# A change to a kernel

A Trainium2 kernel in raw Bass. Each change is traced through the code before it is run; then its result is given, and at the end why.

## The inputs

From the reference program:

~~~python
D_MODEL = 2048
BATCH = 1
SEQ = 256
DEPTH = 1
DEC_BATCH = 1
DEC_SEQ = 64
PAST_LEN = 256
CHUNK = 64
M_HEADS = 8
M_DK = 128
M_DV = 128
F_BIAS = 3.0
A_HEADS = 8
A_KV = 2
A_DH = 128
I_HEADS = 8
I_DH = 64
TOPK_MAX = 256
Q_BLOCK = 128
N_MEM = 256
C_HEADS = 4
C_DH = 256
N_BRANCH = 3
BRANCH_W = 1024
D_FF = 5632
CONV_W = 3
ROPE_THETA = 500000.0
ROPE_FRAC = 4
EPS = 1e-6
NEG = -1e30
IN_SPLITS = (M_HEADS * M_DK, M_HEADS * M_DK, M_HEADS * M_DV, M_HEADS * M_DV, M_HEADS, M_HEADS,
             A_HEADS * A_DH, A_KV * A_DH, A_KV * A_DH, I_HEADS * I_DH, I_DH, I_HEADS,
             C_HEADS * C_DH, N_BRANCH * D_MODEL)
IN_WIDTH = sum(IN_SPLITS)
kernel_name = "hybrid_mlstm_dsa_memxattn_convffn_step"
_drawn_inputs = setup_inputs
def setup_inputs(seed: int = 0) -> dict:
    key = jax.random.key(seed)
    ks = jax.random.split(key, 28)
    f32 = jnp.float32
    def nrm(k, shape, scale=1.0):
        return jax.random.normal(k, shape, f32) * scale
    F2 = 2 * D_FF
    return {
        "x_prompt": nrm(ks[0], (BATCH, SEQ, D_MODEL)),
        "x_sample": nrm(ks[1], (DEC_BATCH, DEC_SEQ, D_MODEL)),
        "mem_prompt": nrm(ks[2], (BATCH, N_MEM, D_MODEL)),
        "cache_dsa_k": nrm(ks[3], (DEPTH, DEC_BATCH, PAST_LEN, A_KV, A_DH)),
        "cache_dsa_v": nrm(ks[4], (DEPTH, DEC_BATCH, PAST_LEN, A_KV, A_DH)),
        "cache_dsa_kidx": nrm(ks[5], (DEPTH, DEC_BATCH, PAST_LEN, I_DH)),
        "state_mlstm_C": nrm(ks[6], (DEPTH, DEC_BATCH, M_HEADS, M_DV, M_DK), M_DK ** -0.5),
        "state_mlstm_n": nrm(ks[7], (DEPTH, DEC_BATCH, M_HEADS, M_DK), M_DK ** -0.5),
        "state_mlstm_m": nrm(ks[8], (DEPTH, DEC_BATCH, M_HEADS)),
        "state_ffn_conv": nrm(ks[9], (DEPTH, DEC_BATCH, CONV_W - 1, F2)),
        "cache_mem_k": nrm(ks[10], (DEPTH, DEC_BATCH, N_MEM, C_HEADS, C_DH)),
        "cache_mem_v": nrm(ks[11], (DEPTH, DEC_BATCH, N_MEM, C_HEADS, C_DH)),
        "g_mix": 1.0 + nrm(ks[12], (DEPTH, D_MODEL), 0.05),
        "w_in": nrm(ks[13], (DEPTH, D_MODEL, IN_WIDTH), D_MODEL ** -0.5),
        "b_igate": nrm(ks[14], (DEPTH, M_HEADS), 0.1),
        "b_fgate": F_BIAS + nrm(ks[15], (DEPTH, M_HEADS), 0.5),
        "w_branch": nrm(ks[16], (DEPTH, N_BRANCH, BRANCH_W, D_MODEL), BRANCH_W ** -0.5),
        "w_out": nrm(ks[17], (DEPTH, D_MODEL, D_MODEL), D_MODEL ** -0.5),
        "g_mem": 1.0 + nrm(ks[18], (DEPTH, D_MODEL), 0.05),
        "w_mem_kv": nrm(ks[19], (DEPTH, D_MODEL, 2 * C_HEADS * C_DH), D_MODEL ** -0.5),
        "g_ffn": 1.0 + nrm(ks[20], (DEPTH, D_MODEL), 0.05),
        "w_up": nrm(ks[21], (DEPTH, D_MODEL, F2), D_MODEL ** -0.5),
        "conv_w": nrm(ks[22], (DEPTH, CONV_W, F2), CONV_W ** -0.5),
        "conv_b": nrm(ks[23], (DEPTH, F2), 0.02),
        "w_down": nrm(ks[24], (DEPTH, D_FF, D_MODEL), D_FF ** -0.5),
        "g_final": 1.0 + nrm(ks[25], (D_MODEL,), 0.05),
    }
def setup_inputs(seed=0):
    import zlib
    import numpy as np
    out = dict(_drawn_inputs(seed))
    spreads = {}
    factors = {'conv_b': 4.487}
    for name, (base, spread) in spreads.items():
        noise = np.random.default_rng([zlib.crc32(name.encode()), seed]).standard_normal(out[name].shape)
        drawn = base * np.exp(spread * noise) if base else spread * noise
        out[name] = __import__('jax').numpy.asarray(drawn.astype(out[name].dtype))
    for name, factor in factors.items():
        out[name] = (out[name] * factor).astype(out[name].dtype)
    return out
~~~

## The kernel

This version passes the check below. Parts that the changes do not touch are left out, as marked.

~~~python
from contextlib import ExitStack, contextmanager
import numpy as np
import concourse.bass as bass
from concourse import mybir
F32 = mybir.dt.float32
F32R = mybir.dt.float32r
ACT = mybir.ActivationFunctionType
ALU = mybir.AluOpType
AX = mybir.AxisListType
ds = bass.ds
P = 128
D = 2048
TP, TS = 256, 64
T = TP + TS
PAST = 256
SS = PAST + TS
CH = 64
NCH = T // CH
KT = D // P
# ... lines 20 to 25 left out
EPS = 1e-6
# ... lines 27 to 31 left out
O_AQ = O_IF + 16
O_AK = O_AQ + 1024
O_AV = O_AK + 256
O_IQ = O_AV + 256
O_IKW = O_IQ + 512
O_CQ = O_IKW + 72
O_G = O_CQ + 1024
WIN = O_G + 3 * D
RING = 4
UK = 8
LEAD = 2
U_C, T_C = 0, 0
U_B, T_B = U_C + CHD * 12, T_C + CHD * 3
U_A, T_A = U_B + 18, T_B + 9
U_Q, T_Q = U_A + MH * 8, T_A + MH * 4
U_G, T_G = U_Q + AH * 2, T_Q + AH
U_O, T_O = U_G + KT * 9, T_G + KT * 6
U_F, T_F = U_O + KT * 2, T_O + KT
UF_G, TF_G = GT * 4 + KT * 2, GT * 2 + KT
UNITS = U_F + GROUPS * UF_G
# ... lines 52 to 58 stand in the diff
BRANCHES = (0, 2, 1)
KV_UNITS = [u for n in range(4) for u in (("k", 0, n), ("v", 0, 2 * n), ("k", 1, n), ("v", 0, 2 * n + 1))]
KV_UNITS += [("k", 2, n) for n in range(4)] + [("v", 1, n) for n in range(8)] + [("k", 3, n) for n in range(4)]
KV_LAST = {(kind, h): j for j, (kind, h, n) in enumerate(KV_UNITS)}
U_CQ, T_CQ = len(KV_UNITS), CHD
MEM_SUM, MEM_ROW, X_SUM, X_ROW = 12, 14, 19, 21
WARM = 24
C_SLOTS = {2: (("scores", 0),), 3: (("probs", 0),), 4: (("values", 0), ("scores", 1)), 5: (("probs", 1),),
           6: (("values", 1), ("scores", 2)), 7: (("probs", 2),), 8: (("values", 2), ("scores", 3)), 9: (("probs", 3),),
           10: (("values", 3),)}
C_V_SPLITS = {2: 0, 3: 1, 5: 2, 7: 3}
C_TURNED = (0, 2, 5, 7, 10)
I_PROMPT, I_ADDED = (0, 2, 6, 8, 12), (0, 4, 10, 14, 20)
C_ID, C_ONE, C_TRI = 0, 128, 256
C_COS128, C_SIN128, C_COS64, C_SIN64 = (384 + n * T for n in range(4))
C_ADM = 384 + 4 * T
CW = C_ADM + KEYS
C_FIRST = 384
SWAP128 = [(n + 16) % 32 for n in range(32)]
SWAP64 = [(n + 8) % 16 if n < 16 else n for n in range(32)]
SHIFT8 = [n + 8 if n < 8 else n for n in range(32)]
def shape_tables():
# ... lines 81 to 86 left out
    for d, oc, os in ((128, C_COS128, C_SIN128), (64, C_COS64, C_SIN64)):
        r, half = d // 4, d // 8
        inv = np.float32(500000.0) ** (-np.arange(half, dtype=np.float32) * np.float32(2.0) / np.float32(r))
        ang = pos[:, None] * inv.astype(np.float32)[None, :]
        for p in range(P):
            q = p % d
            c[p, oc:oc + T] = np.cos(ang[:, q % half]) if q < r else 1.0
            sign = -1.0 if q < half else 1.0
            c[p, os:os + T] = sign * np.sin(ang[:, q % half]) if q < r else 0.0
# ... lines 96 to 99 left out
class Steps:
    def __init__(self, eng, sem):
        self.eng, self.sem, self.n, self.base = eng, sem, 0, 0
    def did(self, ins):
        ins.then_inc(self.sem, 1)
        self.n += 1
    def settle(self):
        self.eng.wait_ge(self.sem, self.base + self.n)
# ... lines 108 to 137 left out
def layer(nc, a, o):
    with ExitStack() as ctx:
# ... lines 140 to 142 left out
        R_XN = R_RING + 3 * RING * UK * P * 4
        R_BC = R_XN + 2 * KT * T * 4
        R_BA = R_BC + 2 * 8 * T * 4
# ... lines 146 to 201 left out
        cqs = wc("c_q_sample", [3, 2, TS])
# ... lines 203 to 261 left out
        qs = wp("q_sample", [2, 2, TS])
# ... lines 263 to 292 left out
        fnv = wf("ffn_norm_var", [3, T])
        hg = at("h_scaled", R_BA, [KT, TP])
        hgs = at("h_scaled_sample", R_BA + KT * TP * 4, [KT, TS])
        ytok = at("y_tokens", R_XN, [3, D])
        gates = nc.dram_tensor("gate_scratch", (MH, 2, XW), F32, kind="Internal").ap()
        psum = [ctx.enter_context(nc.psum_tensor(f"bank{n}", [P, 512], F32)) for n in range(8)]
        G, M = psum[0:2], psum[2:8]
        y_banks = M[0:5] + G
# ... lines 301 to 310 left out
        act_own, dve_own = sem("act_own"), sem("dve_own")
# ... lines 312 to 316 left out
        sums, variances, roots = sem("sums"), sem("variances"), sem("roots")
# ... lines 318 to 329 left out
        i_lg, i_relu, i_acc, i_key = (sem("i_" + n) for n in ("logits", "relu", "score", "sample_keys"))
        g_0, g_f8, g_l, g_a, g_X, g_xo, g_mo = (sem("g_" + n) for n in ("zeros", "f_rows", "ln", "ig_minus_b", "rows",
                                                                         "rows_out", "m_out"))
        a_dm, a_De, a_s0, a_vn, a_sd, a_tok, a_s1, a_dn, a_hn, a_hT, a_co, a_cn, a_ga, a_hi, a_lo, a_out = (
            sem("a_" + n) for n in ("masked", "decays", "scores", "v_tokens", "decayed", "values", "states", "denominators",
                                    "h_tokens", "h_turned", "C_prompt", "C_sample", "gated", "hi", "lo", "C_out"))
        g_e = sem("g_exp_minus_m")
        a_de, a_ds = [sem(f"a_rows_in{e}") for e in range(2)], sem("a_pair_in")
        a_tri = sem("a_pair_mask")
        q_pl, q_vh, q_vl = (sem("q_" + n) for n in ("pT_lo", "v_hi", "v_lo"))
        r_own, q_sw, q_rope, q_sc, q_nm, q_exp, q_pn, q_pt, q_pT, q_pv, q_hi, q_lo = (
            sem("q_" + n) for n in ("rotating", "swapped", "roped", "scores", "negmax", "exp", "probs",
                                    "transposes", "pT", "values", "hi", "lo"))
        m_sum, m_hi, m_lo = (sem("m_" + n) for n in ("sum", "hi", "lo"))
        f_us, f_ext, f_c0, f_conv, f_th, f_y, f_hi, f_lo, f_rms = (
            sem("f_" + n) for n in ("state", "ext", "tap2", "conv", "tanh", "y", "hi", "lo", "rms"))
        h_sq, h_sum, h_hi, h_lo, h_g, h_last = (sem("h_" + n) for n in ("square", "square_sum", "hi", "lo", "scaled", "last_tile"))
        y_T, y_act, y_dve, y_out, u_out = (
            sem(n) for n in ("y_transposed", "y_tokens_act", "y_tokens_dve", "y_out", "u_out"))
        KD = (UK, GT - UK)
# ... lines 350 to 360 stand in the diff
        def kv_stored(eng):
            eng.wait_ge(c_ko, 16 * CHD)
            eng.wait_ge(c_vo, 16 * CHD)
        block = ctx.enter_context(nc.Block())
        @block.sync
        def _(sp):
            def mem_chunk(n):
                sp.dma_start(memT[:, 4 * n:4 * n + 4, :].rearrange("p k t -> p (k t)"),
                             a["memT"][:, n * 4 * NMEM:(n + 1) * 4 * NMEM]).then_inc(mem_in[n], 16)
            def x_chunk(n):
                sp.dma_start(xT[:, 4 * n:4 * n + 4, :].rearrange("p k t -> p (k t)"),
                             a["xT"][:, n * 4 * T:(n + 1) * 4 * T]).then_inc(x_in[n], 16)
            def columns():
                sp.dma_start(ccols[:, :, :].rearrange("p j f -> p (j f)"), a["conv_cols"]).then_inc(rows_in, 16)
                sp.dma_start(mcol[0:MH, :], a["m_state_col"]).then_inc(rows_in, 16)
                sp.dma_start(gbias[0:MH, :], a["if_bias"]).then_inc(rows_in, 16)
            def identity():
                sp.dma_start(K[:, 0:C_FIRST], a["tables"][:, 0:C_FIRST]).then_inc(ident_in, 16)
            def tables():
                sp.dma_start(K[:, C_FIRST:CW], a["tables"][:, C_FIRST:CW]).then_inc(tables_in, 16)
            def load(pl, j, src, n=UK):
                sp.wait_ge(w_lo, pl.free(j))
                sp.sem_inc(sp_passed, 1)
                sp.dma_start(raw[:, pl.slot(j), 0:n, :].rearrange("p k c -> p (k c)"), src).then_inc(raw_in[pl.slot(j)], 16)
# ... lines 385 to 387 left out
            sp.dma_start(raw[:, pl.slot(0), :, :].rearrange("p k c -> p (k c)"), a["w_mem"][0]).then_inc(raw_in[pl.slot(0)], 16)
# ... lines 389 to 404 left out
            with sp.Fori(1, MH) as h:
# ... lines 406 to 408 left out
            with sp.Fori(0, AH // 2) as i:
# ... lines 410 to 412 left out
            with sp.Fori(0, KT // 4) as i:
# ... lines 414 to 416 left out
                        load_unit(pl, 9 * n + j, a["w_in"], i * 24 + (4 * CHD + 18 + 8 * MH + 2 * AH + 6 * n + j))
                    for m in range(3):
                        load_unit(pl, 9 * n + 6 + m, a["w_branch"], i * 12 + (3 * n + m))
            with sp.Fori(0, KT // 2) as i:
                pl = place(U_O, T_O, i, 4, 2)
                for j in range(4):
                    load_unit(pl, j, a["w_out"], i * 4 + j)
            for g in range(GROUPS):
                with sp.Fori(0, GT) as f:
                    pl = place(U_F + g * UF_G, T_F + g * TF_G, f, 4, 2)
                    for j in range(4):
                        load_unit(pl, j, a["w_up"], f * 4 + (4 * g * GT + j))
                pl = place(U_F + g * UF_G + 4 * GT, T_F + g * TF_G + 2 * GT)
                parts = ((0, UK * P), (UK * P, GT * P))
                for part, (c0, c1) in enumerate(parts):
                    for e in range(2):
                        load(pl, 2 * part + e, a["w_down"][g * KT + e][:, c0:c1], KD[part])
                with sp.Fori(1, KT // 2) as i:
                    pl = place(U_F + g * UF_G + 4 * GT, T_F + g * TF_G + 2 * GT, i, 4, 2)
                    for e in range(2):
# ... lines 437 to 443 stand in the diff
            sp.wait_ge(b_kio, 48)
# ... lines 445 to 451 stand in the diff
            pe.sem_inc(c_pv, 2)
            def multiply(pl, t, units, n, m=P, parts=None, each=None, c0=0, between=None):
                b = pl.bank(t)
                pe.wait_ge(bank_read[b], pl.bank_free(t))
                out = G[b][0:m, c0:n]
                for un, (j, hi, lo, k0, nk) in enumerate(units):
                    if un and parts is not None:
                        pe.wait_ge(*parts)
                    if un and between is not None:
                        between()
                    pe.wait_ge(w_lo, pl.through(j))
                    for k in range(nk):
                        if each is not None:
                            pe.wait_ge(*each(k0 + k))
                        h, l = whi[:, pl.slot(j), k, 0:m], wlo[:, pl.slot(j), k, 0:m]
                        pe.matmul(out, h, hi[:, k0 + k, c0:n], start=un == 0 and k == 0, stop=False)
                        pe.matmul(out, h, lo[:, k0 + k, c0:n], start=False, stop=False)
                        last = pe.matmul(out, l, hi[:, k0 + k, c0:n], start=False,
                                         stop=un == len(units) - 1 and k == nk - 1)
                    last.then_inc(w_used, 1)
            def tile_x(pl, t, j, each=None, c0=0):
                multiply(pl, t, [(j, xhi, xlo, 0, UK), (j + 1, xhi, xlo, UK, UK)], T, each=each, c0=c0)
            def k_unit(pl, head, j, un):
                h, l = v_units(whi, pl.slot(j)), v_units(wlo, pl.slot(j))
                for k in range(4):
                    k_ = 4 * un + k
                    if j == 0:
# ... lines 479 to 481 left out
                        for e in range(2):
                            out, c = K_BANKS[head][e], slice(e * P, e * P + P)
# ... lines 484 to 486 left out
                        for e in range(2):
                            out, c = K_BANKS[head][e], slice(e * P, e * P + P)
# ... lines 489 to 492 left out
                    for e in range(2):
                        c = slice(e * P, e * P + P)
# ... lines 495 to 505 left out
            def v_unit(pl, j, un):
                h, l = (w[:, pl.slot(j), :, :].rearrange("p (k four) c -> p k (four c)", four=4) for w in (whi, wlo))
                pe.wait_ge(w_hi, pl.split(j))
                for k in range(2):
                    k_ = 2 * un + k
                    for m in range(2):
                        tok = slice(m * P, m * P + P)
# ... lines 513 to 532 left out
            def c_scores(h):
                pe.wait_ge(c_kl, h + 1)
                pe.wait_ge(c_ql, 2 * h + 2)
                for t in range(2):
                    tok, out = slice(t * P, t * P + P), M[1][:, t * NMEM:(t + 1) * NMEM]
# ... lines 538 to 554 left out
            def c_values(h):
# ... lines 556 to 561 left out
                for d in range(2):
                    b = M[3 + d]
                    c = slice(d * P, d * P + P)
# ... lines 565 to 568 left out
                    for r in (1, 0) if h % 2 else ():
                        x = T - TS * r
                        for m in range(2):
                            last = mm(b[:, x:x + TS], cv[r][:, m, c], c_pTs[:, m, TS * r:TS * r + TS], m == 0, m == 1)
# ... lines 573 to 604 left out
            for t in range(9):
                tile_x(pl, t, 2 * t, c0=CH if 1 <= t < 5 else 0)
                for name, h in C_SLOTS.get(2 * CHD + t, ()):
                    stages[name](h)
                if t == 4:
# ... lines 610 to 612 left out
                    for u in range(3):
                        n = P if u < 2 else TS
# ... lines 615 to 688 left out
            for t in range(4):
                tile_x(pl, t, 2 * t)
                if t == 0:
# ... lines 692 to 696 left out
                    for j in range(2):
                        for u in range(2):
                            turn(M[0][:, u * 256 + j * P:u * 256 + j * P + P], vraw[:, j, u * P:u * P + P])
                        last = turn(M[1][0:TS, j * P:j * P + P], vraw[:, j, TP:T])
# ... lines 701 to 747 left out
            def q_values(i):
                j = i // 2
                v = slice(j * P, j * P + P)
# ... lines 751 to 754 left out
                for u, (out, r) in enumerate(((both, slice(0, TP)), (both[:, :, P:TP], slice(TP, KEYS)))):
# ... lines 756 to 815 left out
                    for e in range(2):
                        b = pl.bank(e)
                        if part == 0:
                            pe.wait_ge(bank_read[b], pl.bank_free(e))
                        elif e == 0:
                            pe.wait_ge(f_lo, GT * (g + 1) + 1)
                        j = 2 * part + e
                        pe.wait_ge(w_lo, pl.through(j))
                        for k in range(KD[part]):
                            h, l = whi[:, pl.slot(j), k, :], wlo[:, pl.slot(j), k, :]
                            y = part * KD[0] + k
                            pe.matmul(G[b][:, 0:T], h, yhi[:, y, :], start=part == 0 and k == 0, stop=False)
                            pe.matmul(G[b][:, 0:T], h, ylo[:, y, :], start=False, stop=False)
                            last = pe.matmul(G[b][:, 0:T], l, yhi[:, y, :], start=False,
                                             stop=part == 1 and k == KD[1] - 1)
                        last.then_inc(w_used, 1)
                with pe.Fori(1, KT // 2) as i:
                    pl = place(U_F + g * UF_G + 4 * GT, T_F + g * TF_G + 2 * GT, i, 4, 2)
                    for e in range(2):
                        multiply(pl, e, [(2 * e, yhi, ylo, 0, KD[0]), (2 * e + 1, yhi, ylo, KD[0], KD[1])], T)
# ... lines 836 to 849 stand in the diff
            pe.wait_ge(h_sum, 2 * KT + 1)
            for u in range(3):
                mm(M[5][:, u:u + 1], hacc[:, u * P:u * P + P], ones, u == 0, False)
            for u in range(3):
                pe.wait_ge(h_sq, 2 * KT + u)
                last = mm(M[5][:, u:u + 1], h2_all[:, u * P:u * P + P], ones, False, u == 2)
            last.then_inc(sums, 1)
            y_turns(0, len(Y_BATCHES))
        @block.scalar
        def _(act):
            act.dma_start(gcols[:, :, :].rearrange("p g k -> p (g k)"), a["gain_cols"]).then_inc(gains_in, 16)
            act.sem_inc(f_us, 1)
            act.sem_inc(bank_read[0], 1)
            act.sem_inc(bank_read[1], 1)
            def split(pl, *units):
                for j in units:
                    j += LEAD
                    act.wait_ge(raw_in[pl.slot(j)], pl.loads(j))
                    act.wait_ge(w_used, pl.free(j))
                    act.copy(whi[:, pl.slot(j), :, :], raw[:, pl.slot(j), :, :]).then_inc(w_hi, 1)
# ... lines 870 to 874 left out
            def root(done, n, v):
                act.wait_ge(variances, done)
                act.activation(v[:, 1, 0:n], v[:, 0, 0:n], ACT.Sqrt).then_inc(roots, 1)
            def mem_his(n):
                for k in (2 * n, 2 * n + 1):
                    act.activation(mhi[:, k, :], memT[:, k, :], ACT.Identity, scale=gcols[:, 1, k:k + 1]).then_inc(mm_hi, 1)
# ... lines 881 to 941 left out
            def c_his(h):
                for d in range(2):
                    act.wait_ge(c_pv, h * 2 + (d + 3))
                    if h % 2:
                        act.copy(bhi[2][:, h * 2 - 2 + d, TP:T], M[3 + d][:, T:T + TS])
                    n = T if h % 2 else TP
                    act.copy(bhi[2][:, h * 2 + d, 0:n], M[3 + d][:, 0:n]).then_inc(c_hi, 1)
            def v_tokens(p):
                act.wait_ge(t_inv, 1)
                act.wait_ge(w_used, pl.through(KV_LAST["v", p]))
                for m in range(2):
                    act.activation(mv[:, 2 * p:2 * p + 2, m, :], G[m][:, :].rearrange("p (h c) -> p h c", h=2), ACT.Identity,
                                   scale=mnv[:, m:m + 1]).then_inc(bank_read[m], 1)
            def v_done(p):
                for m in range(2):
                    act.wait_ge(bank_read[m], pl.bank_read(2 * p + m))
                act.sem_inc(c_mvn, 2)
            after = {0: (lambda: mem_squares(0),), 1: (lambda: mem_chunk(1),), 2: (lambda: mem_squares(1),),
                     4: (lambda: mem_chunk(2),), 6: (lambda: mem_squares(2),), 8: (lambda: mem_chunk(3),),
                     9: (lambda: mem_squares(3),), 12: (lambda: root(1, 2, nvar),), 16: (lambda: v_tokens(0),),
                     19: (lambda: root(2, 3, nvar),)}
# ... lines 963 to 998 left out
            for t in range(9):
# ... lines 1000 to 1010 left out
                if t == 0:
                    act.wait_ge(b_if, 1)
                    act.activation(g_i[0:MH, :], ifw[0:MH, :], ACT.Identity, bias=gbias[0:MH, 0:1])
                    act.wait_ge(g_f8, 1)
                    act.activation(g_f[0:MH, :], fsh[0:MH, :], ACT.Identity, bias=gbias[0:MH, 1:2]).then_inc(act_own, 1)
# ... lines 1016 to 1048 left out
            def a_tokens_scaled(h):
                act.wait_ge(a_dn, h + 1)
                for u in range(3 if h % 2 else 2):
                    last = act.activation(hn[:, u, :], M[4][:, u * (P + 1):u * (P + 1) + P], ACT.Identity, scale=den[:, 4 + u:5 + u])
# ... lines 1053 to 1065 left out
            def a_head(i, h, e, lo, stored):
                pl = head(i, e)
                for t in range(4):
                    split(pl, 2 * t, 2 * t + 1)
                    if t == 0:
# ... lines 1071 to 1077 left out
                        else:
# ... lines 1079 to 1082 left out
                            act.copy(vns[0:TS, :], M[1][0:TS, 0:256]).then_inc(b_v, 1)
# ... lines 1084 to 1106 left out
            def q_exps(i):
                act.wait_ge(q_nm, i + 1)
                for e in range(2):
                    for u, keys in enumerate((slice(0, P), slice(P, KEYS))):
# ... lines 1111 to 1179 left out
            def last_square():
                act.wait_ge(h_sum, 2 * KT + 1)
                for u in range(3):
                    act.wait_ge(h_last, u + 1)
                    t = slice(u * P, u * P + X_ROWS[u])
                    act.activation(h2[:, t], hT[:, KT - 1, t], ACT.Square).then_inc(h_sq, 1)
            for k0, k1, done in ((0, 2, hT_in), (2, KT, hT_rest)):
                act.dma_start(hT[:, k0:k1, :].rearrange("p k t -> p (k t)"), a["xT"][:, k0 * T:k1 * T]).then_inc(done, 16)
            with act.Fori(0, KT // 2) as i:
                pl = place(U_O, T_O, i, 4, 2)
                for e in range(2):
                    split(pl, 2 * e, 2 * e + 1)
                    square(pl, e, i * 2 + e, i * 2 + (e + 1))
                    act.activation(xhi[:, i * 2 + e, :], hT[:, i * 2 + e, :], ACT.Identity,
                                   scale=gcols[:, 2, ds(i * 2 + e, 1)]).then_inc(h_hi, 1)
            def conv_inputs(pl, e, pair, col):
# ... lines 1196 to 1198 left out
                act.activation(cbuf[:, e, 0:T + 2], ext[:, e, 2:E2], ACT.Identity, scale=ccols[:, 2, ds(col, 1)],
# ... lines 1200 to 1205 left out
            def up(g, f, first):
# ... lines 1207 to 1211 left out
                elif g == 0:
                    root(3, T, fnv)
# ... lines 1214 to 1218 left out
            def h_tail(pl, e, k, last=False):
# ... lines 1220 to 1223 left out
                act.activation(hg[:, k, :], hT[:, k, 0:TP], ACT.Identity, scale=gcols[:, 3, ds(k, 1)])
                act.activation(hgs[:, k, :], hT[:, k, TP:T], ACT.Identity, scale=gcols[:, 3, ds(k, 1)]).then_inc(h_g, 1)
            for g in range(GROUPS):
                up(g, 0, True)
                with act.Fori(1, GT) as f:
                    up(g, f, False)
                y_part(GT - 1, g * GT + (GT - 1))
                u0, t0 = U_F + g * UF_G + 4 * GT, T_F + g * TF_G + 2 * GT
                if g < GROUPS - 1:
                    with act.Fori(0, KT // 2) as i:
                        split(place(u0, t0, i, 4, 2), 0, 1, 2, 3)
            pl = place(u0, t0)
            split(pl, 0, 1, 2, 3)
            h_tail(pl, 0, 0)
            with act.Fori(1, KT // 2 - 1) as i:
                pl = place(u0, t0, i, 4, 2)
                split(pl, 0, 1)
                h_tail(place(u0 - 4, t0 - 2, i, 4, 2), 1, i * 2 - 1)
                split(pl, 2, 3)
                h_tail(pl, 0, i * 2)
            pl = place(UNITS - 4, T_END - 2)
            split(pl, 0, 1)
            h_tail(place(UNITS - 8, T_END - 4), 1, KT - 3)
            act.activation(fnv[:, 1, 8:9], fnv[:, 2, 8:9], ACT.Sqrt)
# ... lines 1248 to 1262 stand in the diff
            dve.memset(zeros[:, :, :].bitcast(F32), 0.0).then_inc(t_zero, 1)
            dve.sem_inc(w_lo, RING)
            dve.sem_inc(c_lo, 2)
            for s_ in (m_sum, m_lo, f_y, f_lo):
                dve.sem_inc(s_, 1)
            f32 = lambda ap: ap.bitcast(F32)
            def split(pl, *units):
                for j in units:
                    j += LEAD
                    dve.wait_ge(w_hi, pl.split(j))
                    dve.tensor_tensor(wlo[:, pl.slot(j), :, :], raw[:, pl.slot(j), :, :],
                                      f32(whi[:, pl.slot(j), :, :]), ALU.subtract).then_inc(w_lo, 1)
            def read_tile(pl, t, j, out, m=P, n=T):
                dve.wait_ge(w_used, pl.through(j))
                b = pl.bank(t)
                dve.tensor_copy(out, G[b][0:m, 0:n]).then_inc(bank_read[b], 1)
            def lo_part(out, x, hi, done):
                dve.tensor_tensor(out, x, f32(hi), ALU.subtract).then_inc(done, 1)
            def rms(which, n, total, v):
                dve.tensor_scalar(v[:, 0, 0:n], total, 1.0 / D, EPS, ALU.mult, ALU.add).then_inc(variances, 1)
                dve.wait_ge(roots, which + 1)
                own.did(dve.reciprocal(v[:, 2, 0:n], v[:, 1, 0:n]))
                own.settle()
                own.did(dve.scalar_tensor_tensor(v[:, 1, 0:n], v[:, 2, 0:n], -0.5, v[:, 2, 0:n], ALU.mult, ALU.mult))
                own.settle()
                own.did(dve.tensor_tensor(v[:, 1, 0:n], v[:, 1, 0:n], v[:, 0, 0:n], ALU.mult))
                own.settle()
                own.did(dve.scalar_tensor_tensor(v[:, 2, 0:n], v[:, 1, 0:n], 1.5, v[:, 2, 0:n], ALU.add, ALU.mult))
# ... lines 1291 to 1295 left out
            def square_part(n):
                dve.wait_ge(t_sq, n + 1)
                x = sq[:, n % 2, :, :].rearrange("p k t -> p (k t)")
                own.did(dve.tensor_tensor(x[:, 0:512], x[:, 0:512], x[:, 512:1024], ALU.add))
                own.settle()
                dve.tensor_tensor(sq_part[:, n, 0:NMEM], x[:, 0:NMEM], x[:, NMEM:512], ALU.add).then_inc(t_red, 1)
            def square_sum():
                dve.wait_ge(t_red, 4)
                own.did(dve.tensor_tensor(sq_part[:, 0:2, 0:NMEM], sq_part[:, 0:2, 0:NMEM], sq_part[:, 2:4, 0:NMEM], ALU.add))
                own.settle()
                dve.tensor_tensor(sq_sum[:, 0, 0:NMEM], sq_part[:, 0, 0:NMEM], sq_part[:, 1, 0:NMEM], ALU.add).then_inc(t_sum, 1)
            def inverse_columns(n, widths):
                cols = len(widths)
                dve.wait_ge(t_tot, n + 1)
                rms(n, cols, M[n][:, 0:cols], nvar)
                own.settle()
# ... lines 1312 to 1321 left out
            def inverse_row(n, out, width):
                dve.wait_ge(t_row, n + 1)
                own.did(dve.tensor_copy(out[:, :], M[n][:, 0:width]))
                own.settle()
                if n == 0:
                    dve.sem_inc(t_minv, 1)
            def k_features(h):
# ... lines 1329 to 1337 left out
                own.settle()
                for e in range(2):
                    own.did(dve.tensor_tensor(kf[:, h, e, :], kf[:, h, e, :], K_BANKS[h][e][:, 0:NMEM], ALU.add))
                own.settle()
# ... lines 1342 to 1356 left out
            for n in range(2):
                dve.wait_ge(w_hi if n else hi_first, 1)
                u = slice(4 * n, 4 * n + 4)
# ... lines 1360 to 1365 left out
            def c_softmax(h):
# ... lines 1367 to 1372 left out
                own.settle()
                dve.tensor_scalar(c_st[:, 1, 0:n], c_st[:, 0, 0:n], -1.0 / 16, None, ALU.mult).then_inc(c_nm, 1)
                dve.wait_ge(c_exp, h + 1)
                own.did(dve.reciprocal(c_st[:, 3, 0:n], c_st[:, 2, 0:n]))
                own.settle()
# ... lines 1378 to 1394 left out
            def c_q_lo(n):
# ... lines 1396 to 1402 left out
                dve.sem_inc(bank_read[b], 1)
            def c_los(h):
                for d in range(2):
                    dve.wait_ge(c_hi, h * 2 + (d + 1))
                    if h % 2:
                        k = h * 2 - 2 + d
                        dve.tensor_tensor(blo[2][:, k, TP:T], M[3 + d][:, T:T + TS], f32(bhi[2][:, k, TP:T]), ALU.subtract)
                    n = T if h % 2 else TP
                    lo_part(blo[2][:, h * 2 + d, 0:n], M[3 + d][:, 0:n], bhi[2][:, h * 2 + d, 0:n], c_lo)
            after = {0: (lambda: square_part(0),), 1: (lambda: mem_los(2), lambda: mem_los(3)), 2: (lambda: square_part(1),),
# ... lines 1413 to 1416 left out
                     19: (lambda: inverse_columns(1, (P, P, TS)),), 20: (lambda: k_features(2),),
# ... lines 1418 to 1437 left out
            def m_rows():
# ... lines 1439 to 1441 left out
                own.settle()
                own.did(dve.tensor_tensor_scan(mrow[0:MH, 0:TP], lf[0:MH, 0:TP], g_i[0:MH, 0:TP], 0.0, ALU.add, ALU.max))
                own.did(dve.tensor_tensor_scan(mrow[0:MH, TP:T], lf[0:MH, TP:T], g_i[0:MH, TP:T], mcol[0:MH, 0:1],
                                               ALU.add, ALU.max))
            parts = ((0, X_0, 0, TP), (1, X_0 + CH, CH, TP), (0, X_2, P, TP), (1, X_2 + CH, P + CH, TP), (0, X_4, TP, T))
            def b_rows():
                for half, x, t0, t1 in parts:
                    own.did(dve.tensor_tensor_scan(xr[0:MH, half, x:x + t1 - t0], lf[0:MH, t0:t1], zrow[0:MH, t0:t1],
                                                   0.0, ALU.add, ALU.add))
                own.settle()
            def a_rows():
                for half, x, t0, t1 in parts:
                    last = dve.tensor_tensor(arow[0:MH, t0:t0 + CH], g_i[0:MH, t0:t0 + CH], xr[0:MH, half, x:x + CH],
                                             ALU.subtract)
                own.did(last)
                dve.sem_inc(dve_passed, 1)
                own.settle()
                own.did(dve.tensor_copy(mrow[0:MH, T:T + CH], mrow[0:MH, TP:T]))
                own.did(dve.tensor_copy(arow[0:MH, T:T + CH], arow[0:MH, TP:T]))
                own.settle()
                dve.sem_inc(g_a, 1)
                for half in range(2):
                    own.did(dve.scalar_tensor_tensor(xr[0:MH, half, X_I:XW], xr[0:MH, 0, X_4:X_E], mcol[0:MH, 0:1],
                                                     mrow[0:MH, TP:T], ALU.add, ALU.subtract))
                own.settle()
            def x_rows():
                for half, x, t0, t1 in parts:
                    y = xr[0:MH, half, x:x + t1 - t0]
                    last = dve.tensor_tensor(y, y, mrow[0:MH, t0:t1], ALU.subtract)
                last.then_inc(g_X, 1)
            score = [msk[0:P, 0:P], msk[0:P, P:KEYS], msk[0:TS, KEYS:KEYS + SS]]
            both = msk[:, KEYS:KEYS + SS]
            def accs(n):
                for e in range(2):
                    h = 2 * n + e
                    dve.wait_ge(i_relu, I_PROMPT[n] + e + 1)
                    for u, keys in enumerate((slice(0, P), slice(P, KEYS))):
# ... lines 1479 to 1481 left out
                        else:
                            dve.wait_ge(i_acc, I_ADDED[n] + u + 1 if e else I_ADDED[n - 1] + u + 3)
                            dve.scalar_tensor_tensor(score[u], rlp[:, e, keys], w, score[u],
                                                     ALU.mult, ALU.add).then_inc(i_acc, 1)
                for e in range(2) if n % 2 else ():
# ... lines 1487 to 1491 left out
                    else:
                        dve.wait_ge(i_acc, I_ADDED[n] + 5 if e else I_ADDED[1] + 6)
                        dve.scalar_tensor_tensor(both, rls[:, e, :], w, both, ALU.mult, ALU.add).then_inc(i_acc, 1)
# ... lines 1495 to 1501 left out
            for t in range(9):
                split(pl, 2 * t, 2 * t + 1)
                b = pl.bank(t)
                if t == 0:
# ... lines 1506 to 1509 left out
                    own.settle()
                    dve.sem_inc(bank_read[b], 1)
                    dve.sem_inc(b_if, 1)
# ... lines 1513 to 1528 left out
                if t == 5:
# ... lines 1530 to 1532 left out
                    own.did(dve.tensor_scalar(iw[0:TS, 2, :], M[2][0:TS, 80:88], IH ** -0.5, None, ALU.mult))
                    own.did(dve.tensor_scalar(iw[TS:P, 2, 0:6], M[2][0:TS, 82:88], IH ** -0.5, None, ALU.mult))
                    own.settle()
                    dve.sem_inc(b_iw, 1)
# ... lines 1537 to 1553 left out
            def select(*us):
                for u in us:
                    own.did(dve.max(top8[0:P if u < 2 else TS, u, :], score[u]))
                own.settle()
                dve.sem_inc(dve_passed, 1)
                for u in us:
                    own.did(dve.match_replace(score[u], top8[0:P if u < 2 else TS, u, :], score[u], TAKEN))
                own.settle()
            def a_mask(i, e):
                tri = K[:, C_TRI:C_TRI + P]
                dve.wait_ge(a_de[e], i * 32 + 32)
                dve.tensor_tensor(DE[:, e, 0:P], DE[:, e, 0:P], tri, ALU.add)
                last = dve.tensor_tensor(DE[:, e, X_2:X_4], DE[:, e, X_2:X_4], tri, ALU.add)
                if e:
                    dve.wait_ge(a_pad, 1)
                    dve.wait_ge(a_ds, 96 * (i + 1))
                    last = dve.tensor_tensor(DEs[:, :], DEs[:, :], tri2[:, :], ALU.add)
                last.then_inc(a_dm, 1)
            def a_decay(h, e):
# ... lines 1573 to 1578 left out
                if e:
                    dve.tensor_tensor(SD[:, KEYS:KEYS + P], M[2][:, KEYS:KEYS + P], DEs[:, :], ALU.mult)
                    q = a_sample(h // 2, 0)
                    for n in range(2):
                        r = slice(n * CH, n * CH + CH)
# ... lines 1584 to 1586 left out
            def a_combine(h, e, stored):
# ... lines 1588 to 1592 left out
                own.settle()
                own.did(dve.tensor_tensor(den[:, 0:n], den[:, 0:n], d, ALU.max))
                own.settle()
                dve.reciprocal(den[:, 4:4 + n], den[:, 0:n]).then_inc(a_dn, 1)
                if e:
# ... lines 1598 to 1601 left out
                    for n in range(2):
                        last = dve.scalar_tensor_tensor(co[:, 1 + n, 0:P + 1], cs[:, n, 0:P + 1], DEi[:, n, CH - 1:CH],
                                                        M[3][:, (n + 1) * (P + 1):(n + 2) * (P + 1)], ALU.mult, ALU.add)
                    last.then_inc(a_cn, 1)
            def a_gated(h, e):
                dve.wait_ge(a_hT, h + 1)
                last = dve.scalar_tensor_tensor(ga[:, 0:TP], a_prompt(e, 3), 1.0, M[5][:, 0:TP], ALU.add, ALU.mult)
                if e:
                    last = dve.scalar_tensor_tensor(ga[:, TP:TP + P], a_sample(h // 2, 3), 1.0, M[5][:, TP:KEYS], ALU.add, ALU.mult)
# ... lines 1611 to 1642 left out
            own.did(dve.tensor_copy(rls[0:TS, 0, :], msk[TS:P, KEYS:KEYS + SS]))
            own.settle()
            own.did(dve.tensor_tensor(score[2], score[2], rls[0:TS, 0, :], ALU.add))
            own.did(dve.tensor_tensor(msk[:, 0:KEYS], msk[:, 0:KEYS], K[:, C_ADM:C_ADM + KEYS], ALU.add))
            own.settle()
# ... lines 1648 to 1660 left out
            own.settle()
# ... lines 1662 to 1664 left out
            own.settle()
            def q_masked(i):
                dve.wait_ge(q_sc, i + 1)
                for e in range(2):
                    dve.scalar_tensor_tensor(pp[:, e, :], M[e][:, 0:KEYS], P ** -0.5, msk[:, 0:KEYS], ALU.mult, ALU.add)
                own.did(dve.scalar_tensor_tensor(ps[:, 0:SS], M[2][:, 0:SS], P ** -0.5, msk[:, KEYS:KEYS + SS], ALU.mult, ALU.add))
                own.settle()
# ... lines 1672 to 1674 left out
                own.settle()
# ... lines 1676 to 1680 left out
            def q_probs(i):
                dve.wait_ge(q_exp, i + 1)
                own.did(dve.reciprocal(q_st[:, 0, :], q_st[:, 2, :]))
                own.settle()
                for e in range(2):
                    for u, keys in enumerate((slice(0, P), slice(P, KEYS))):
# ... lines 1687 to 1719 left out
            def merge_tiles(i, stages):
                pl = place(U_G, T_G, i, 36, 24)
                for n in range(4):
# ... lines 1723 to 1727 left out
                    for m, b in enumerate(BRANCHES):
# ... lines 1729 to 1736 left out
                        dve.scalar_tensor_tensor(gtmp[:, :] if m else acc[:, :], th[:, b, :], 1.0, G[bank][:, 0:T],
                                                 ALU.add, ALU.mult).then_inc(bank_read[bank], 1)
                        dve.wait_ge(bank_read[bank], pl.bank_read(t))
                        if m:
                            add = dve.tensor_tensor(acc[:, :], acc[:, :], gtmp[:, :], ALU.add)
                            if m == 1:
                                own.did(add)
                                own.settle()
                            else:
                                add.then_inc(m_sum, 1)
# ... lines 1747 to 1754 left out
            def add_h(pl, e, k, j=None):
                dve.wait_ge(w_used, pl.through(2 * e + 1 if j is None else j))
                b = pl.bank(e)
                dve.tensor_tensor(hT[:, k, :], hT[:, k, :], G[b][:, 0:T], ALU.add).then_inc(bank_read[b], 1)
            def add_square(squared, summed):
                dve.wait_ge(h_sq, squared)
                dve.wait_ge(h_sum, summed)
                dve.tensor_tensor(hacc[:, 0:T], hacc[:, 0:T], h2, ALU.add).then_inc(h_sum, 1)
# ... lines 1763 to 1782 left out
            def taps(e, pair, col, pl):
# ... lines 1784 to 1786 left out
                dve.tensor_tensor(ext[:, e, 2:2 + TP], G[b][:, 0:TP], fnv[:, 2, 0:TP], ALU.mult)
                dve.tensor_tensor(ext[:, e, TP + 4:E2], G[b][:, TP:T], fnv[:, 2, TP:T], ALU.mult).then_inc(bank_read[b], 1)
# ... lines 1789 to 1791 left out
                own.did(dve.scalar_tensor_tensor(c, ext[:, e, 1:T + 3], ccols[:, 1, ds(col, 1)], c, ALU.mult, ALU.add))
                own.settle()
                dve.scalar_tensor_tensor(c, ext[:, e, 0:T + 2], ccols[:, 0, ds(col, 1)], c, ALU.mult, ALU.add)\
                   .then_inc(f_conv, 1)
            def silu(pair):
                dve.wait_ge(f_th, pair + 1)
                own.did(dve.scalar_tensor_tensor(gth[:, 0:T + 2], gth[:, 0:T + 2], 1.0, cbuf[:, 0, 0:T + 2],
                                                 ALU.add, ALU.mult))
# ... lines 1800 to 1807 left out
            def up(g, f, first):
# ... lines 1809 to 1813 left out
                elif g == 0:
                    dve.wait_ge(sums, 1)
                    rms(2, T, M[0][:, 0:T], fnv)
                    own.settle()
# ... lines 1818 to 1838 left out
            dve.wait_ge(variances, 3)
# ... lines 1840 to 1845 left out
            add_h(pl, 1, 1, 3)
            add_square(KT + 1, KT + 2)
            with dve.Fori(1, KT // 2 - 1) as i:
                pl = place(u0, t0, i, 4, 2)
                split(pl, 0, 1)
                add_square(i * 2 + KT, i * 2 + (KT + 1))
                add_h(pl, 0, i * 2)
                split(pl, 2, 3)
                add_square(i * 2 + (KT + 1), i * 2 + (KT + 2))
                add_h(pl, 1, i * 2 + 1)
            pl = place(UNITS - 4, T_END - 2)
            split(pl, 0, 1)
            add_square(2 * KT - 2, 2 * KT - 1)
            add_h(pl, 0, KT - 2)
            add_square(2 * KT - 1, 2 * KT)
            dve.wait_ge(w_used, pl.through(3))
            b = pl.bank(1)
            for u in range(3):
                t = slice(u * P, u * P + X_ROWS[u])
                dve.tensor_tensor(hT[:, KT - 1, t], hT[:, KT - 1, t], G[b][:, t], ALU.add).then_inc(h_last, 1)
# ... lines 1866 to 1882 stand in the diff
            def wait(s_, value):
                pool.wait_ge(s_, value)
                pool.sem_inc(pool_passed, 1)
            def k_load(h):
                if h >= 2:
                    pool.wait_ge(c_sc, 2)
                pool.dma_start(ckT[:, h % 2, :, :].rearrange("p d m -> p (d m)"), a["cache_mem_kT"][h]).then_inc(c_ck, 16)
            def v_load(h):
                if h >= 2:
                    pool.wait_ge(c_pv, 6)
                pool.dma_start(cv[h % 2][:, :, :].rearrange("p m c -> p (m c)"), a["cache_mem_v"][h]).then_inc(c_cv, 16)
            def k_store(h):
                pool.wait_ge(c_kf, h + 1)
                pool.dma_start(o["p_mem_k"][h], kf[:, h, :, :].rearrange("p d m -> p (d m)")).then_inc(c_ko, 16)
            def v_store(h):
                pool.wait_ge(c_mvn, h + 1)
                pool.dma_start(o["p_mem_v"][h], mv[:, h, :, :].rearrange("p m c -> p (m c)")).then_inc(c_vo, 16)
            def x_square_part(c):
                pool.wait_ge(t_sq, c + 5)
                x = sq[:, c % 2, :, :].rearrange("p k t -> p (k t)")
                pool.tensor_tensor(x[:, 0:2 * T], x[:, 0:2 * T], x[:, 2 * T:4 * T], ALU.add).then_inc(p_own, 1)
# ... lines 1904 to 1906 left out
                pool.tensor_tensor(sq_part[:, c % 2, :], x[:, 0:T], x[:, T:2 * T], ALU.add).then_inc(x_red, 1)
                pool.wait_ge(x_red, c + 1)
                if c:
                    out = sq_sum[:, 1, :] if c == 3 else sq_part[:, c % 2, :]
                    pool.tensor_tensor(out, sq_part[:, 0, :], sq_part[:, 1, :], ALU.add).then_inc(x_sum if c == 3 else p_own, 1)
                else:
                    pool.sem_inc(p_own, 1)
# ... lines 1914 to 1947 left out
            def rope(n, swapped, parts, cos, sin, done):
# ... lines 1949 to 1954 left out
                for x, lo, hi in parts:
                    last = pool.tensor_tensor(x, x, swapped[:, lo:hi], ALU.add)
# ... lines 1957 to 1975 left out
            def a_load(h, e):
                for half in range(2):
                    pool.dma_start(DE[half * 64:half * 64 + 64, e, :],
                                   gates[ds(h, 1), half, 0:KEYS].broadcast_to([64, KEYS])).then_inc(a_de[e], 16)
            def pair_load(h):
                for e in range(2):
                    r = slice(e * CH, e * CH + CH)
# ... lines 1983 to 2010 left out
            store(o["p_v"][0, 0].rearrange("t j d -> t (j d)"), o["s_v"][0, 0].rearrange("t j d -> t (j d)"),
                  vnp[:, :, :], vns[0:TS, :], b_vo)
# ... lines 2013 to 2032 left out
OUTS = {"y_prompt": (1, TP, D), "y_sample": (P, D // 2), "p_k": (P, 2, TP), "p_v": (1, 1, TP, 2, 128), "kidx": (64, T),
        "p_C": (MH, P, P + 1), "p_m": (1, 1, MH), "conv": (P, 8 * FT),
        "p_mem_k": (CHD, P, 2 * NMEM), "p_mem_v": (CHD, P, 2 * 256), "s_k": (P, 2, TS), "s_v": (1, 1, TS, 2, 128),
# ... lines 2036 to 2042 left out
def lay_out(x):
    w_in = x["w_in"][0]
    small_tile = np.zeros((D, P), np.float32)
# ... lines 2046 to 2048 left out
    wide = np.concatenate([w_in, small_tile], axis=1)
# ... lines 2050 to 2053 left out
    starts += [O_G + b * D + n * P for n in range(KT) for b in range(3)]
# ... lines 2055 to 2059 left out
    return {
        "w_mem": np.stack([row_tiles(w_mem[n * 256:n * 256 + 256, 1024 + h * 512:1536 + h * 512] if kind == "v" else
                                     w_mem[n * 512:n * 512 + 512, h * 256:h * 256 + 256]) for kind, h, n in KV_UNITS]),
        "w_in": column_tiles(wide, starts),
        "w_branch": np.stack([row_tiles(w_br[b][:, n * P:n * P + P]) for n in range(KT) for b in BRANCHES]),
        "w_out": column_tiles(x["w_out"][0], range(0, D, P)),
# ... lines 2066 to 2078 left out
def returned(r):
# ... lines 2080 to 2085 left out
    y_sample = r["y_sample"].reshape(2, TS, KT // 2, P).transpose(1, 2, 0, 3).reshape(1, TS, D)
    return (r["y_prompt"], y_sample, k["p_k"], r["p_v"], ki[None, None, 0:TP], c["p_C"], r["p_C"][None, None, :, :, P], r["p_m"], p_conv,
            mem_k, mem_v, k["s_k"], r["s_v"], ki[None, None, TP:T], c["s_C"], r["s_C"][None, None, :, :, P], r["s_m"], s_conv)
def kernel(**inputs):
# ... lines 2090 to 2100 left out
    return tuple(np.ascontiguousarray(x) for x in returned({n: r.results[0][f"out_{n}"] for n in OUTS}))
~~~

## The check

Each version is built for the chip and then run in the instruction-level simulator with its race detector on. The run must end, and the outputs must be finite and agree with the reference within bounds. A version can fail by a data race, a semaphore race, a deadlock, NaN or inf, wrong values, a read of memory that it has not written, or a refusal by the build. The simulator fills memory that was never written with NaN and refuses most reads of bytes that still belong to an earlier tile.

## Change 1, to the kernel above

~~~diff
--- before.py
+++ after.py
@@ -52,7 +52,8 @@
 T_END = T_F + GROUPS * TF_G
 X_ROWS = (P, P, TS)
 KEYS = P + TP
-Y_BATCHES = ((0, 0), (0, 1), (1, 0), (1, 1), (2, 0), (2, 1), (0, 2), (0, 3), (1, 2), (1, 3))
+Y_BATCHES = ((0, 0, 2), (0, 2, 2), (0, 4, 2), (0, 6, 2), (1, 0, 4), (1, 4, 4), (2, 0, 4), (2, 4, 4),
+             (0, 8, 4), (0, 12, 4), (1, 8, 4), (1, 12, 4))
 X_0, X_2, X_4, X_E = 0, TP, KEYS, KEYS + CH
 X_I = X_E
 XW = X_I + CH
@@ -350,11 +351,11 @@
         def v_units(w, slot):
             return w[:, slot, :, :].rearrange("p (k two) c -> p k (two c)", two=2)
         def y_store(eng, n):
-            u, half = Y_BATCHES[2 * n][0], Y_BATCHES[2 * n][1] // 2
+            u, k, count = Y_BATCHES[2 * n]
             eng.wait_ge(y_act, n + 1)
             eng.wait_ge(y_dve, n + 1)
             if u < 2:
-                c = slice(half * (D // 2), (half + 1) * (D // 2))
+                c = slice(k * P, (k + 2 * count) * P)
                 eng.dma_start(o["y_prompt"][0].rearrange("(u p) n -> u p n", p=P)[u][:, c], ytok[:, u, c]).then_inc(y_out, 16)
             else:
                 eng.dma_start(o["y_sample"], ytok[:, 2, 0:D // 2]).then_inc(y_out, 16)
@@ -437,7 +438,7 @@
                         for part, (c0, c1) in enumerate(parts):
                             w = a["w_down"][ds(i * 2 + (g * KT + e), 1)].rearrange("o p c -> (o p) c")
                             load(pl, 2 * e + part, w[:, c0:c1], KD[part])
-            for n in (0, 1, 2, 4):
+            for n in (0, 1, 2, 3, 5):
                 y_store(sp, n)
             kv_stored(sp)
             sp.wait_ge(b_vo, 32)
@@ -445,7 +446,7 @@
             sp.wait_ge(g_mo, 32)
             sp.wait_ge(a_out, 32 * MH)
             sp.wait_ge(u_out, 16)
-            sp.wait_ge(y_out, 80)
+            sp.wait_ge(y_out, 96)
         @block.tensor
         def _(pe):
             pe.sem_inc(w_used, RING)
@@ -836,14 +837,14 @@
             pl = place(UNITS - 4, T_END - 2)
             def y_turns(n0, n1):
                 for n in range(n0, n1):
-                    u, q = Y_BATCHES[n]
-                    pe.wait_ge(h_g, 8 * q + 8 if u == 2 else 4 * q + 4)
+                    u, k0, count = Y_BATCHES[n]
+                    pe.wait_ge(h_g, 2 * (k0 + count) if u == 2 else k0 + count)
                     if n >= 7:
                         pe.wait_ge(y_dve if (n - 7) % 2 else y_act, (n - 7) // 2 + 1)
                     elif n >= 5:
                         pe.wait_ge(bank_read[n - 5], pl.bank_read((n - 5 - pl.bank(0)) % 2))
-                    for k in range(4):
-                        x = hg[:, 4 * q + k, u * P:u * P + P] if u < 2 else hgs[:, 8 * q + 2 * k:8 * q + 2 * k + 2, :].rearrange("p k t -> p (k t)")
+                    for k in range(count):
+                        x = hg[:, k0 + k, u * P:u * P + P] if u < 2 else hgs[:, 2 * (k0 + k):2 * (k0 + k) + 2, :].rearrange("p k t -> p (k t)")
                         last = pe.transpose(y_banks[n % 7][:, k * P:k * P + P], x, ident)
                     last.then_inc(y_T, 1)
             ones = K[:, C_ONE:C_ONE + 1]
@@ -1248,15 +1249,13 @@
             for e in range(2):
                 h_tail(pl, e, KT - 2 + e, e == 1)
             root(4, 3, fnv)
-            act.wait_ge(f_rms, 2)
             for n in range(0, len(Y_BATCHES), 2):
-                u, q = Y_BATCHES[n]
+                u, k, count = Y_BATCHES[n]
                 act.wait_ge(y_T, n + 1)
-                if u == 2:
-                    act.wait_ge(f_rms, 3)
-                act.activation(ytok[:, u, q * 4 * P:(q + 1) * 4 * P], y_banks[n % 7][:, :], ACT.Identity,
+                act.wait_ge(f_rms, u + 1)
+                act.activation(ytok[:, u, k * P:(k + count) * P], y_banks[n % 7][:, 0:count * P], ACT.Identity,
                                scale=fnv[:, 2, u:u + 1]).then_inc(y_act, 1)
-            y_store(act, 3)
+            y_store(act, 4)
         @block.vector
         def _(dve):
             own = Steps(dve, dve_own)
@@ -1866,17 +1865,29 @@
             dve.wait_ge(h_last, 3)
             dve.sem_inc(bank_read[b], 1)
             dve.wait_ge(sums, 2)
-            rms(3, 3, M[5][:, 0:3], fnv)
-            dve.wait_ge(dve_own, own.n)
-            dve.sem_inc(f_rms, 2)
+            var, half, root, step, r = fnv[:, 0, 0:3], fnv[:, 0, 16:19], fnv[:, 1, 0:3], fnv[:, 1, 16:19], fnv[:, 2, 16:19]
+            dve.tensor_scalar(var, M[5][:, 0:3], 1.0 / D, EPS, ALU.mult, ALU.add).then_inc(variances, 1)
+            dve.wait_ge(variances, 4)
+            own.did(dve.tensor_scalar(half, var, -0.5, None, ALU.mult))
+            dve.wait_ge(roots, 4)
+            own.did(dve.reciprocal(r, root))
+            own.settle()
+            own.did(dve.tensor_scalar(step[:, 0:1], r[:, 0:1], half[:, 0:1], r[:, 0:1], ALU.mult, ALU.mult))
+            own.did(dve.tensor_tensor(step[:, 1:3], r[:, 1:3], half[:, 1:3], ALU.mult))
+            own.settle()
+            dve.tensor_scalar(fnv[:, 2, 0:1], step[:, 0:1], 1.5, r[:, 0:1], ALU.add, ALU.mult).then_inc(f_rms, 1)
             for n in range(1, len(Y_BATCHES), 2):
-                u, q = Y_BATCHES[n]
+                u, k, count = Y_BATCHES[n]
                 dve.wait_ge(y_T, n + 1)
-                if u == 2:
-                    dve.wait_ge(f_rms, 3)
-                dve.tensor_scalar(ytok[:, u, q * 4 * P:(q + 1) * 4 * P], y_banks[n % 7][:, :],
+                dve.wait_ge(f_rms, u + 1)
+                dve.tensor_scalar(ytok[:, u, k * P:(k + count) * P], y_banks[n % 7][:, 0:count * P],
                                   fnv[:, 2, u:u + 1], None, ALU.mult).then_inc(y_dve, 1)
                 if n == 1:
+                    own.did(dve.tensor_tensor(step[:, 1:3], step[:, 1:3], r[:, 1:3], ALU.mult))
+                    own.settle()
+                    dve.scalar_tensor_tensor(fnv[:, 2, 1:3], step[:, 1:3], 1.5, r[:, 1:3], ALU.add, ALU.mult).then_inc(f_rms, 1)
+                if n == 3:
+                    dve.wait_ge(f_rms, 2)
                     dve.tensor_copy(fnv[TS:P, 2, 2:3], fnv[0:TS, 2, 2:3]).then_inc(f_rms, 1)
         @block.gpsimd
         def _(pool):
~~~

### Trace

1. The hunks, in order.
- `Y_BATCHES` goes from ten pairs to twelve triples (u, first block, block count).
- `y_store` takes its columns from k and count; it touches `ytok`, `y_prompt`, `y_sample`, `y_out`.
- SP stores pairs 0, 1, 2, 3, 5 and waits for `y_out` 96.
- `y_turns` transposes `count` blocks per batch from `hg` or `hgs` into `y_banks[n % 7]`.
- The ACT loop waits for `f_rms` at u + 1 per batch, scales `count * P` columns, and stores pair 4.
- The DVE tail replaces `rms(3, ...)` by an open Newton step using columns 16:19 of `fnv` rows 0, 1, 2. `f_rms` reaches 1, 2, 3 from three instructions.

2. Coverage. For u=0 the batches are blocks 0-1, 2-3, 4-5, 6-7, 8-11, 12-15: sixteen blocks. For u=1 they are 0-3, 4-7, 8-11, 12-15. For u=2 they are 0-3, 4-7, and each block packs two 64-token tiles, so all sixteen tiles are taken. In `hgs` the slice is `2 * (k0 + k)`: k0=4, k=3 gives tiles 14 and 15. The result lands at `ytok[:, 2, 0:1024]`, which `y_sample` of (P, D//2) expects.

3. Stores. Pair n consists of batches 2n and 2n+1, and each pair has equal counts. Pair 0 gives columns 0:512, pair 1 512:1024, pair 2 (u=1) 0:1024, pair 3 is u=2, pair 4 (u=0) has k=8, count=4, so 1024:2048, and pair 5 (u=1) 1024:2048. Each waits for `y_act` and `y_dve` at n + 1. ACT's loop handles batch 2n as its (n+1)th and DVE's handles 2n+1 as its (n+1)th, so the counts match. Six DMAs at 16 make 96, which is the waited value.

4. PE waits on `h_g`. Each `h_tail` adds one per k. Batch 0 needs 2, batch 3 needs 8, batch 9 needs 16; u=2 needs 8 and 16. The maximum of 16 equals KT, and the old form used the same scale (4q+4 up to 16). All `h_tail` calls precede `root(4, 3, fnv)` on ACT and do not depend on `y_T`, so this wait ends.

5. PSUM reuse. Batches 0-4 use M[0..4], 5 and 6 use G[0], G[1], and 7-11 reuse M[0..4].
- n=7: M[0], read by ACT batch 0; wait `y_act` 1.
- n=8: M[1], DVE batch 1; wait `y_dve` 1.
- n=9: M[2], ACT batch 2, its second; wait `y_act` 2.
- n=10: M[3], DVE batch 3; wait `y_dve` 2.
- n=11: M[4], ACT batch 4, its third; wait `y_act` 3.
Every wait names the right reader. M[5], read by the variance, is not among them. For n=5 and 6 the `bank_read` waits stay, fed by the last `add_h` and by `dve.sem_inc(bank_read[b], 1)`. A two-block batch writes columns 0:256 and its reader takes `0:count * P`, so no stale column is read.

6. Can these close a cycle? PE at n=11 needs ACT batch 4 (u=1), which needs `f_rms` 2. DVE raises that right after its batch 1, which needs only `y_T` 2 and `f_rms` 1. ACT batch 6 (u=2) needs `f_rms` 3, raised after DVE batch 3, needing `y_T` 4. PE gives `y_T` 4 before any reuse wait. ACT's store of pair 4 needs `y_dve` 5, DVE batch 9, and PE can issue 9 once `y_act` is 2. No cycle appears.

7. Arithmetic of the tail. With v the variance, half = -0.5v and r = 1/root. Column 0: step = r·half·r, then (step + 1.5)·r. Columns 1:3: step = r·half, later times r, then (step + 1.5)·r. Both are the old Newton result r(1.5 - 0.5vr²). The r multiplication missing in the first line for 1:3 is supplied in the `n == 1` block before its use.

8. Same-engine dependencies, since the DRAIN does not protect them (the Trainium skill, VectorE: a `[P,1]` statistic used as the next operation's scalar is read stale without a semaphore).
- `var` then `half`: `dve.wait_ge(variances, 4)`. Three earlier `rms` calls gave 3, so 4 means this write.
- `root`: `roots` 4, after ACT's `root(4, 3, fnv)`.
- `half` and `r` then `step`: `own.settle()` covers both counted writes.
- `step` then `fnv[:, 2, 0:1]`: the second settle.
- `fnv[:, 2, 0:1]` as scalar in batch 1: `f_rms` 1.
- `step[:, 1:3]` in place, then the final product: settle between.
- Copy of column 2: `dve.wait_ge(f_rms, 2)`. DVE batch 5 waits for 2 and batch 7 for 3.
The removed `dve.wait_ge(dve_own, own.n)` guarded a final own-counted write; that write now signals `f_rms` itself. Whether `own.base` is right at this place is decided in left-out lines, but the removed `rms` used `own.settle()` at the same place, outside any loop.

9. Cross-engine overlap in `fnv`. Columns 16:19 are new scratch. ACT writes row 1 columns 0:3 at root 4 and column 8 as a warm-up, and reads row 2 column 8; none meets 16:19. ACT's earlier full-width root over row 1 was followed by DVE's `roots` 3 wait. `taps` and `rms` read row 2 earlier on DVE, and `dve.wait_ge(variances, 4)` waits for a later DVE instruction before any new write of row 2. While DVE writes columns 1:3 of row 2, ACT may read column 0 only; during the copy to column 2 of partitions 64-127, ACT may read columns 0 or 1. Bytes are disjoint. DVE's and ACT's `ytok` slices are disjoint too.

10. Is `f_rms` ambiguous? Only the DVE raises it in printed lines, in issue order by 1, 1, 1. A hidden base would have broken the old wait for 3 as well. Each threshold has one meeting increment.

11. Legality. `tensor_scalar` with two fp32 `[P, 1]` pointer scalars has equal dtypes. The form with 1.5 and `r[:, 0:1]` mixes immediate and pointer; the skill's page on DVE scalar operands says an immediate is fp32 whatever the other scalar's dtype, which is consistent with mixing them. No new instruction takes two PSUM tensors. The slices stay in T = 320. Names `half`, `root`, `step`, `r` become locals of the vector function; printed nested functions bind their own `half` and `r`, and ACT's `root` function belongs to another scope.

12. Weighing. No fault was found in printed lines. The riskiest new access is the write of `fnv[:, 2, 1:3]` while ACT already scales with column 0, followed by u=1 reads. It is closed by disjoint columns and by `act.wait_ge(f_rms, u + 1)`. The remaining risk lies in left-out uses of `fnv` or `own`. The forecast is that the version will pass.

Verdict before the run: it passes the check (chance of passing: 89 in 100).

### Result

The version passed the check. It also gave the right result on a Trainium2 chip.

## Why change 1 passed

A near version failed with a data race:

~~~text
PsumBankConflict: PSUM bank conflict (core 0): Activation READ(bank2) and the earlier DVE READ(bank2) both use PSUM bank 2, partitions 0-31, and nothing orders them: the earlier instruction is DVE instruction #1901 and engine Activation is only synchronized with DVE instructions through #1900.
[cut]
~~~

From that version to this one (the hunks that bear on the fault; one other is left out):

~~~diff
--- before.py
+++ after.py
@@ -53,6 +53,6 @@
 X_ROWS = (P, P, TS)
 KEYS = P + TP
-Y_STORES = ((0, 0, 1), (0, 1, 1), (1, 0, 2), (2, 0, 4), (0, 2, 2), (1, 2, 2))
-Y_BATCHES = ((0, 0), (0, 1), (1, 0), (1, 1), (2, 0), (2, 1), (0, 2), (0, 3), (1, 2), (1, 3))
+Y_BATCHES = ((0, 0, 2), (0, 2, 2), (0, 4, 2), (0, 6, 2), (1, 0, 4), (1, 4, 4), (2, 0, 4), (2, 4, 4),
+             (0, 8, 4), (0, 12, 4), (1, 8, 4), (1, 12, 4))
 X_0, X_2, X_4, X_E = 0, TP, KEYS, KEYS + CH
 X_I = X_E
@@ -838,14 +838,12 @@
             def y_turns(n0, n1):
                 for n in range(n0, n1):
-                    u, q = Y_BATCHES[n]
-                    pe.wait_ge(h_g, 8 * q + 8 if u == 2 else 4 * q + 4)
+                    u, k0, count = Y_BATCHES[n]
+                    pe.wait_ge(h_g, 2 * (k0 + count) if u == 2 else k0 + count)
                     if n >= 7:
-                        pe.wait_ge(y_act, n - 6)
-                        if n < 9:
-                            pe.wait_ge(y_dve, n - 6)
+                        pe.wait_ge(y_dve if (n - 7) % 2 else y_act, (n - 7) // 2 + 1)
                     elif n >= 5:
                         pe.wait_ge(bank_read[n - 5], pl.bank_read((n - 5 - pl.bank(0)) % 2))
-                    for k in range(4):
-                        x = hg[:, 4 * q + k, u * P:u * P + P] if u < 2 else hgs[:, 8 * q + 2 * k:8 * q + 2 * k + 2, :].rearrange("p k t -> p (k t)")
+                    for k in range(count):
+                        x = hg[:, k0 + k, u * P:u * P + P] if u < 2 else hgs[:, 2 * (k0 + k):2 * (k0 + k) + 2, :].rearrange("p k t -> p (k t)")
                         last = pe.transpose(y_banks[n % 7][:, k * P:k * P + P], x, ident)
                     last.then_inc(y_T, 1)
@@ -1252,9 +1250,9 @@
                 h_tail(pl, e, KT - 2 + e, e == 1)
             root(4, 3, fnv)
-            for n, c0, c1 in ((0, 0, 256), (1, 0, 256)) + tuple((n, 0, 512) for n in range(2, len(Y_BATCHES), 2)):
-                u, q = Y_BATCHES[n]
+            for n in range(0, len(Y_BATCHES), 2):
+                u, k, count = Y_BATCHES[n]
                 act.wait_ge(y_T, n + 1)
                 act.wait_ge(f_rms, u + 1)
-                act.activation(ytok[:, u, q * 4 * P + c0:q * 4 * P + c1], y_banks[n % 7][:, c0:c1], ACT.Identity,
+                act.activation(ytok[:, u, k * P:(k + count) * P], y_banks[n % 7][:, 0:count * P], ACT.Identity,
                                scale=fnv[:, 2, u:u + 1]).then_inc(y_act, 1)
             y_store(act, 4)
@@ -1879,19 +1877,17 @@
             own.settle()
             dve.tensor_scalar(fnv[:, 2, 0:1], step[:, 0:1], 1.5, r[:, 0:1], ALU.add, ALU.mult).then_inc(f_rms, 1)
-            def scaled(n, c0, c1):
-                u, q = Y_BATCHES[n]
+            for n in range(1, len(Y_BATCHES), 2):
+                u, k, count = Y_BATCHES[n]
                 dve.wait_ge(y_T, n + 1)
                 dve.wait_ge(f_rms, u + 1)
-                dve.tensor_scalar(ytok[:, u, q * 4 * P + c0:q * 4 * P + c1], y_banks[n % 7][:, c0:c1],
+                dve.tensor_scalar(ytok[:, u, k * P:(k + count) * P], y_banks[n % 7][:, 0:count * P],
                                   fnv[:, 2, u:u + 1], None, ALU.mult).then_inc(y_dve, 1)
-            scaled(0, 256, 512)
-            own.did(dve.tensor_tensor(step[:, 1:3], step[:, 1:3], r[:, 1:3], ALU.mult))
-            own.settle()
-            dve.scalar_tensor_tensor(fnv[:, 2, 1:3], step[:, 1:3], 1.5, r[:, 1:3], ALU.add, ALU.mult).then_inc(f_rms, 1)
-            scaled(1, 256, 512)
-            dve.wait_ge(f_rms, 2)
-            dve.tensor_copy(fnv[TS:P, 2, 2:3], fnv[0:TS, 2, 2:3]).then_inc(f_rms, 1)
-            for n in range(3, len(Y_BATCHES), 2):
-                scaled(n, 0, 512)
+                if n == 1:
+                    own.did(dve.tensor_tensor(step[:, 1:3], step[:, 1:3], r[:, 1:3], ALU.mult))
+                    own.settle()
+                    dve.scalar_tensor_tensor(fnv[:, 2, 1:3], step[:, 1:3], 1.5, r[:, 1:3], ALU.add, ALU.mult).then_inc(f_rms, 1)
+                if n == 3:
+                    dve.wait_ge(f_rms, 2)
+                    dve.tensor_copy(fnv[TS:P, 2, 2:3], fnv[0:TS, 2, 2:3]).then_inc(f_rms, 1)
         @block.gpsimd
         def _(pool):
~~~

The easiest break was two engines reading one PSUM bank at once. `y_banks[0]` is `M[0]`, which is `psum[2]`. The near version gave the first two batches to both engines: ACT took columns 0:256 through `((0, 0, 256), (1, 0, 256))`, and DVE took the rest through `scaled(0, 256, 512)` and `scaled(1, 256, 512)`. For batch 0 both waited only for `y_T` 1 and `f_rms` 1. The message names an Activation read and DVE read #1901 of bank 2, with ACT synchronized only through #1900. The likely pair is the two batch 0 reads. The PSUM page states the rule: two different engines may not access one bank × quadrant at once, reads included, even at disjoint columns.

This version makes the batches smaller instead of splitting a bank. ACT runs `range(0, len(Y_BATCHES), 2)` and DVE runs `range(1, len(Y_BATCHES), 2)`, so each batch has one reader, and batches 0 to 6 lie in seven different banks. Batches 7 to 11 reuse `M[0]` to `M[4]` behind `pe.wait_ge(y_dve if (n - 7) % 2 else y_act, (n - 7) // 2 + 1)`. The new reader then waits on `y_T`, which orders it behind the old one.

The trace in hindsight. The forecast was right. Step 5 decided it: each reuse wait names the engine that read the bank before, and its five thresholds 1, 1, 2, 2, 3 recount correctly. The gap is that no step asks whether ACT and DVE can read one bank together. Step 12 instead calls the write of `fnv[:, 2, 1:3]` the riskiest access, while the near version broke on bank 2. Steps 3 and 5 hold the material for the closure (even batches on ACT, odd on DVE, one bank per batch) without drawing it. The pass settles, for the simulated run, step 8's doubt about `own.base` and step 12's about left-out uses of `fnv`. The separate chip run gave the right result.

To carry over. When a PSUM drain is divided between ScalarE and VectorE, check that each bank has one reading engine at a time, since disjoint columns do not help, and that a wait reaching the earlier reader precedes each reuse of a bank.
